# A change to a kernel

A Trainium2 kernel in raw Bass for eight cores. Each change is traced through the code before it is run; then its result is given, and at the end why.

## The inputs

From the reference program:

~~~python
D_MODEL = 1024
BATCH = 8
SEQ = 4096
DEPTH = 2
N_EVEN = (DEPTH + 1) // 2
N_ODD = DEPTH // 2
D_A = D_MODEL // 2
CONV_WIDTH = 31
CONV_PAD = CONV_WIDTH // 2
N_POOL = 4
POOL_WINDOWS = (2, 4, 8, 16)
D_B = D_MODEL // 2
G_POOL = D_B // N_POOL
N_FOURIER = 4
D_C = D_MODEL // 2
H_C = D_C // N_FOURIER
N_SGU = 4
D_D = D_MODEL // 2
H_D = D_D // N_SGU
CHUNK = 128
D_IN_EVEN = 2 * D_A + D_B
D_IN_ODD = D_C + 2 * D_D
D_MIX = D_A + D_B
D_FF = ((8 * D_MODEL // 3 + 255) // 256) * 256
EPS = 1e-6
kernel_name = "hybrid_conv_pool_fourier_sgu_encoder"
def setup_inputs(seed: int = 0) -> dict:
    key = jax.random.key(seed)
    ks = jax.random.split(key, 24)
    f32 = jnp.float32
    nrm = lambda k, shape, scale: jax.random.normal(k, shape, f32) * scale
    return {
        'x': jax.random.normal(ks[0], (BATCH, SEQ, D_MODEL), f32),
        'mix_norm_g': 1.0 + nrm(ks[1], (DEPTH, D_MODEL), 0.02),
        'ffn_norm_g': 1.0 + nrm(ks[2], (DEPTH, D_MODEL), 0.02),
        'ev_w_in': nrm(ks[3], (N_EVEN, D_MODEL, D_IN_EVEN), D_MODEL ** -0.5),
        'ev_conv_w': nrm(ks[4], (N_EVEN, CONV_WIDTH, D_A), CONV_WIDTH ** -0.5),
        'ev_conv_b': nrm(ks[5], (N_EVEN, D_A), 0.02),
        'ev_ln_g': 1.0 + nrm(ks[6], (N_EVEN, D_A), 0.02),
        'ev_ln_b': nrm(ks[7], (N_EVEN, D_A), 0.02),
        'ev_pool_w': nrm(ks[8], (N_EVEN, N_POOL, G_POOL, G_POOL), G_POOL ** -0.5),
        'ev_pool_scale': 1.0 + nrm(ks[9], (N_EVEN, N_POOL, G_POOL), 0.02),
        'ev_w_out': nrm(ks[10], (N_EVEN, D_MIX, D_MODEL), D_MIX ** -0.5),
        'od_w_in': nrm(ks[11], (N_ODD, D_MODEL, D_IN_ODD), D_MODEL ** -0.5),
        'od_fourier_w': nrm(ks[12], (N_ODD, N_FOURIER, H_C, H_C), H_C ** -0.5),
        'od_v_ln_g': 1.0 + nrm(ks[13], (N_ODD, N_SGU, H_D), 0.02),
        'od_v_ln_b': nrm(ks[14], (N_ODD, N_SGU, H_D), 0.02),
        'od_spatial_w': nrm(ks[15], (N_ODD, N_SGU, CHUNK, CHUNK), CHUNK ** -0.5),
        'od_spatial_b': 1.0 + nrm(ks[16], (N_ODD, N_SGU, CHUNK), 0.02),
        'od_w_out': nrm(ks[17], (N_ODD, D_MIX, D_MODEL), D_MIX ** -0.5),
        'ffn_w_gate': nrm(ks[18], (DEPTH, D_MODEL, D_FF), D_MODEL ** -0.5),
        'ffn_w_up': nrm(ks[19], (DEPTH, D_MODEL, D_FF), D_MODEL ** -0.5),
        'ffn_w_down': nrm(ks[20], (DEPTH, D_FF, D_MODEL), D_FF ** -0.5),
        'final_norm_g': 1.0 + nrm(ks[21], (D_MODEL,), 0.02),
    }
~~~

## The kernel

This version passes the check below. Parts that the changes do not touch are left out, as marked.

~~~python
import numpy as np
from contextlib import ExitStack
import concourse.bass as bass
import concourse.mybir as mybir
from concourse.bass_utils import run_bass_kernel_spmd
F32 = mybir.dt.float32
BF16 = mybir.dt.bfloat16
AF = mybir.ActivationFunctionType
ALU = mybir.AluOpType
S = 4096
D = 1024
DFF = 2816
NT = S // 128
NJ = DFF // 128
EPS = 1e-6
KB = 1024
NSLOT = 4
# ... lines 18 to 22 left out
    def to(self, *key):
        self.n += self.step
        self.count[key] = self.n
        return self.sem, self.step
    def at(self, *key):
        return self.sem, (self.step if self.known is None else self.known[key])
# ... lines 29 to 33 left out
    def wait_ge(self, *events):
        for sem, n in events:
            if n and self.passed.get(id(sem), 0) < n:
                self.engine.wait_ge(sem, n)
                self.passed[id(sem)] = n
# ... lines 39 to 90 left out
def program(nc, known):
# ... lines 92 to 97 left out
    wst = nc.dram_tensor("wst", [2, NJ, 128, 8, 512], BF16, kind="Internal").ap()
    parked = nc.dram_tensor("parked", [2, 128, 7, D], BF16, kind="Internal").ap()
# ... lines 100 to 111 left out
    pe, act, dve, pool, sp = [Queue(e) for e in (nc.tensor, nc.scalar, nc.vector, nc.gpsimd, nc.sync)]
# ... lines 113 to 165 left out
    wgu = [tile("wgu", 168 * KB, [NSLOT, 4, 4, 128], BF16), tile("wgu", 152 * KB, [NSLOT, 4, 4, 128], BF16)]
# ... lines 167 to 214 left out
    cast_st, sums_st, wsl_ld = landing("cast_st", 2), landing("sums_st", NSLOT), landing("wsl_ld", 3)
    park_st, park_ld = landing("park_st"), landing("park_ld")
    wo_ld, wgu_ld, wd_ld = landing("wo_ld", 4), landing("wgu_ld", NSLOT), landing("wd_ld", 4)
# ... lines 218 to 221 left out
    warmed, gain, prod, trp, utp, gv, pqm, cvm, wfm, lnt, opm, gu, dn = [signal(n) for n in (
        "warmed", "gain", "prod", "trp", "utp", "gv", "pqm", "cvm", "wfm", "lnt", "opm", "gu", "dn")]
    cm, um, vm, svm, setm, f1m, fxm, fgm = [signal(n) for n in ("cm", "um", "vm", "svm", "setm", "f1m", "fxm", "fgm")]
# ... lines 225 to 227 left out
    init, scaled, wsum, hsum, summed, hT_dve, umul, pooled, wgen, gscaled, wfv, bn, aggr, lnm, added, mul = [signal(n) for n in (
        "init", "scaled", "wsum", "hsum", "summed", "hT_dve", "umul", "pooled", "wgen", "gscaled", "wfv", "bn", "aggr", "lnm", "added", "mul")]
# ... lines 230 to 317 left out
    def op_at(c, j, lag):
        return [8 * (c + 1) + n for n in range(8) if c < 3 and
                min(NJ, max(0, (5 * n // 2 + 1 if c else 3 + 2 * n) + lag)) == j]
# ... lines 321 to 338 left out
    def tensor_engine():
# ... lines 340 to 385 left out
        def conv(i, blk):
# ... lines 387 to 396 left out
            last.then_inc(*cvm.to(i, blk))
# ... lines 398 to 412 left out
        def out_proj(l, t, part=None):
# ... lines 414 to 417 left out
            for nh in range(2):
                for kk in order if part is None else order[4 * part:4 * part + 4]:
# ... lines 420 to 422 left out
                    elif l == 0:
                        pe.wait_ge(lns.at(t // 2))
                    elif kk >= 4:
# ... lines 426 to 431 left out
        def gate_up(l, c, j, h):
            n = c * NJ + j
            t0 = c * 8 + h * 4
            for w in range(2):
                b = take(1, ("gu", l, n, h, w), (mul if w else silu).at(l, n, h))
                pe.wait_ge(wgu_ld[n % NSLOT].at(l, n), *[hT(l, t) for t in range(t0, t0 + 4)])
                for kk in range(8):
                    last = mm(ps[:, b, :], lhsT=wgu[l][:, n % NSLOT, BLOCK[w][kk // 4], kk % 4, :], rhs=BIG[:, t0:t0 + 4, kk, :],
                              start=kk == 0, stop=kk == 7)
                last.then_inc(*gu.to(l, n, h, w))
# ... lines 442 to 448 left out
        def product(l, c, j, name):
# ... lines 450 to 456 left out
            elif name == "P2":
                bank(4, ("X", l, n), summed.at(l, n, "gate 0"))
            elif name == "P7":
                bank(2 + j % 2, ("Z", l, n), summed.at(l, n, "gate 1"))
            elif name == "P6":
                pe.wait_ge(copied.at(l, n, "P1"))
            elif name == "P5":
                pe.wait_ge(copied.at(l, n, "P1 + P6"))
            elif name == "P3":
# ... lines 466 to 475 left out
        def sevenths(l, c):
            for j in range(NJ):
# ... lines 478 to 480 left out
                for t in op_at(c, j, 1):
# ... lines 482 to 486 left out
                for t in op_at(c, j, 1):
# ... lines 488 to 507 left out
        def feed_forward(l):
            for c in range(4):
# ... lines 510 to 514 left out
                for j, h in slices(c):
                    if c == 0 and h == 0 and j < 4:
                        if j < 3:
                            to_channels((l, 5 + j), hb_op(l, 5 + j), hT(l, 5 + j))
                        elif l == 0:
# ... lines 520 to 524 left out
                    if h == 1:
                        for t in op_at(c, j, 1):
# ... lines 527 to 672 left out
        def twiddles(h, groups):
            for n in groups:
# ... lines 675 to 681 left out
                last.then_inc(*fgm.to(h, n))
# ... lines 683 to 689 left out
        for i in range(NT):
# ... lines 691 to 694 left out
            elif i < 16:
# ... lines 696 to 727 left out
    def scalar_engine():
# ... lines 729 to 767 left out
        def conv_out(i, blk):
            act.wait_ge(cvm.at(i, blk))
# ... lines 770 to 793 left out
        def square_op(l, t):
            act.wait_ge(added.at(l, "op", t))
            if 4 <= t < 8:
                act.wait_ge(trp.at(l, t - 4))
            elif t >= 9 and t % 8 > 0:
                act.wait_ge(op_spill.at(l, t - 1))
            elif t >= 16 and l == 0:
                act.wait_ge(mix_st[0].at(t - 10))
            square((l, t), hb_op(l, t), row(l, "op", t))
        def square_ff(l, t):
# ... lines 804 to 806 left out
            elif t % 8 == 1 and t < 24:
                act.wait_ge(hT_dve.at(l, t + 14))
            elif l == 0:
# ... lines 810 to 820 left out
        def sevenths(l, c):
            for j in range(NJ + 1):
                n = c * NJ + j
                if j:
                    copy_out(l, c, j - 1, "P1 + P6 + P5", fourth[l, c][:], mul.at(l, n - 2, 1))
                if j < NJ:
                    copy_out(l, c, j, "P1", first[l, c][j % 2][:],
                             *([mul.at(l, n - 2, 0)] if j > 1 else [mul.at(l, n - 1 - j, 1), sums_st[3].at(l, NJ - 3)]))
                    if j == 0:
                        square_ff(l, c * 8 - 1)
                    silu_of(l, c, j, 0)
                    copy_out(l, c, j, "P1 + P6", second[l, c][j % 2][:],
                             mul.at(l, n - 2, 1) if j > 1 else
                             (park_st.at(l), prod.at(l, 2 * NJ - 1, "P4"), opm.at(l, NT - 1, None, 1))[c - 1])
                if j:
                    silu_of(l, c, j - 1, 1)
                for t in op_at(c, j, 1) if j < NJ else []:
                    square_op(l, t)
        def store_sums(l, n):
            w, s = wgu[l][:, n % NSLOT], n % NSLOT
            act.wait_ge(wsum.at(l, n, "T4"))
            nc.scalar.dma_start(out=wst[l, n][:, 4:8].rearrange("p a n -> p (a n)"),
                                in_=w.rearrange("p a k q -> p (a k q)")).then_inc(*sums_st[s].to(l, n))
        def feed_forward(l):
            for c in range(4):
                if c:
                    sevenths(l, c)
                for j, h in slices(c) if c == 0 else []:
                    n = c * NJ + j
                    if c == 0 and h == 0 and j < 3:
                        channels_out((l, 5 + j), 5 + j)
                    if h and j:
                        store_sums(l, n - 1)
                    act.wait_ge(gu.at(l, n, h, 0), *tmp_free(l, n, h))
                    activation(out=tmp[:], in_=ps[:, bank_of["gu", l, n, h, 0], :],
# ... lines 856 to 864 stand in the diff
                                    ln_norm(4 + m)
                                if j == 2 * m + 5:
                                    ln_norm(8 + m)
                if c == 0:
                    store_sums(l, NJ - 1)
                for i in range(8):
                    if l == 0 and c == 0:
                        ln_silu(LN_LATE[i])
                    if i < 7 or (l, c) == (0, 3):
                        square_ff(l, c * 8 + i)
        before = {}
        prior = None
        for l in range(2):
            for c in range(4):
                for j, h in slices(c):
                    before[l, c * NJ + j, h] = prior
                    prior = (l, c * NJ + j, h)
        def tmp_free(l, n, h):
            return [mul.at(*before[l, n, h])] if before[l, n, h] else []
        act.wait_ge(init.at("silw"))
        activation(out=silw[:, 0:2], in_=silw[:, 0:2], func=AF.Sigmoid)
        square_in(0)
        square_in(1)
        channels_out(("in", 0), 0)
        square_in(2)
        square_in(3)
        gate_half(0, 0)
        gate_half(1, 0)
        channels_out(("in", 2), 2)
        gate_half(2, 0)
        square_in(4)
        gate_half(3, 0)
# ... lines 897 to 949 left out
        for i in range(8):
            if i in (2, 4, 6):
                channels_out((0, i - 2), i - 2)
            square_op(0, i)
# ... lines 954 to 989 left out
        def twiddled(h, n):
            act.wait_ge(fgm.at(h, n))
# ... lines 992 to 1006 left out
        for i in range(NT):
# ... lines 1008 to 1011 left out
            elif i < 16:
# ... lines 1013 to 1035 left out
        for i in range(8):
            if 2 <= i < 7:
                channels_out((1, i - 2), i - 2)
            square_op(1, i)
# ... lines 1040 to 1048 left out
    def vector_engine():
        tt, stt, copy = nc.vector.tensor_tensor, nc.vector.scalar_tensor_tensor, nc.vector.tensor_copy
# ... lines 1051 to 1080 left out
        def pool_unit(f, sl, g, step):
# ... lines 1082 to 1087 left out
            if step == 0:
# ... lines 1089 to 1104 left out
                elif sl == 1:
# ... lines 1106 to 1119 left out
            elif step <= g:
# ... lines 1121 to 1125 left out
            else:
# ... lines 1127 to 1130 left out
                if at_edge:
# ... lines 1132 to 1135 left out
                    tt(out=sub[:, 0:n], in0=sub[:, 0:n], in1=BIG[:, top + e0:top + e1, 4 * hi + g, qe],
                       op=ALU.subtract).then_inc(*pooled.to(f, sl, g, "edge"))
                    dve.wait_ge(pooled.now())
                stt(out=BIG[:, top + half:top + 16, 4 + g, q0:q0 + 64], in0=a[:, 0:16 - half, 1:65], scalar=1.0 / w,
                    in1=X(half, 16, q0, q0 + 64), op0=ALU.mult,
                    op1=ALU.subtract).then_inc(*pooled.to(f, sl, g, "mean"))
                stt(out=BIG[:, top:top + half, 4 + g, q0:q0 + 64], in0=a[:, 16 - half:16, 0:64], scalar=1.0 / w,
                    in1=X(0, half, q0, q0 + 64), op0=ALU.mult,
                    op1=ALU.subtract).then_inc(*pooled.to(f, sl, g, "mean 0"))
# ... lines 1145 to 1156 left out
        def weights(i):
            if i == 0:
                dve.wait_ge(wsh_ld.at(), conv_ld.at(), hT_in(28), hT_in(29))
            elif i == 2:
                dve.wait_ge(pqm.at(7, 3))
            elif i >= 4:
                dve.wait_ge(cvm.at(i - 4, 1))
# ... lines 1164 to 1166 left out
        def ln_stat(n, part=None):
            t0, t1 = LN_GROUPS[n]
            r = n % 2
            ta, tb = (t0, t1) if part is None else (t0 + 2 * part, t0 + 2 * part + 2)
            dve.wait_ge(cvo.at(15, t0 // 16))
            if n in LN_BEFORE:
                dve.wait_ge(lroot.at(LN_BEFORE[n]), lnm.at(LN_BEFORE[n]))
            for t in range(ta, tb):
                dve.wait_ge(aggr.now())
                nc.vector.bn_stats(out=bst[:, t - t0, :], in_=z[t // 16][:, t % 16, :]).then_inc(*bn.to(t))
            dve.wait_ge(bn.now())
            for t in range(ta, tb):
                nc.vector.bn_aggr(out=mv[:, r, t - t0, :], in_=bst[:, t - t0, :]).then_inc(*aggr.to(n, t))
        def ln_shift(n):
            t0, t1 = LN_GROUPS[n]
            r, m = n % 2, t1 - t0
            dve.wait_ge(lroot.at(n))
            stt(out=rs[:, r, 1, 0:m], in0=mv[:, r, 0:m, 0], scalar=-1.0, in1=rs[:, r, 0, 0:m], op0=ALU.mult,
                op1=ALU.mult).then_inc(*lnm.to(n))
        def fold_out(g):
            dve.wait_ge(wfm.at(g, 1))
            copy(out=wo[0][:, 4 + g, 512:1024], in_=ps[:, bank_of["wf", g] + 1, :]).then_inc(*wfv.to(g))
        def gain_scaled(i, t, o):
            dve.wait_ge(gbc_ld.at(i))
            ts(out=o, in0=t[:], scalar1=RD, scalar2=None, op0=ALU.mult).then_inc(*gscaled.to(i))
        def add_op(l, t):
            b = bank_of["op", l, t]
            x = row(l, "op", t)
            dve.wait_ge(row_ld(l, "op", t), opm.at(l, t, 1 if l == 0 and t < 2 else None, 1))
            tt(out=x, in0=x, in1=flat(b), op=ALU.add).then_inc(*added.to(l, "op", t))
        def scale_op(l, t):
            g = gbc1[:] if l == 0 and t < 8 else flat(6)
            scale((l, t), hb_op(l, t), row(l, "op", t), g, gscaled.at("up" if l == 0 and t >= 8 else 1 + 2 * l))
        def add_ff(l, t):
            b = bank_of["dn", l, t]
            x = row(l, "ff", t)
            dve.wait_ge(row_ld(l, "ff", t), dn.at(l, t, 1))
            tt(out=x, in0=x, in1=flat(b), op=ALU.add).then_inc(*added.to(l, "ff", t))
        def scale_ff(l, t):
            if l == 0:
# ... lines 1207 to 1222 stand in the diff
            dve.wait_ge(*[hT(l, t) for t in range(8 * c, 8 * c + 8)])
            dve.wait_ge(gu.at(l, NJ - 1, 1, 1) if c == 1 else prod.at(l, c * NJ - 1, "P4"))
            tt(out=s[0], in0=part(1, 0), in1=part(1, 1), op=ALU.add).then_inc(*hsum.to(l, c, 0))
            tt(out=s[2], in0=part(0, 0), in1=part(1, 0), op=ALU.subtract).then_inc(*hsum.to(l, c, 2))
            dve.wait_ge(hsum.at(l, c, 0))
            tt(out=s[1], in0=s[0], in1=part(0, 0), op=ALU.subtract).then_inc(*hsum.to(l, c, 1))
            dve.wait_ge(hsum.at(l, c, 1))
            tt(out=s[3], in0=part(0, 1), in1=s[1], op=ALU.subtract).then_inc(*hsum.to(l, c, 3))
        def add_half(l, t, nh):
            x = row(l, "op", t)[:, nh * 512:(nh + 1) * 512]
            dve.wait_ge(row_ld(l, "op", t), opm.at(l, t, None, nh))
            tt(out=x, in0=x, in1=ps[:, bank_of["op", l, t, nh], :], op=ALU.add).then_inc(*added.to(l, "op", t, nh))
            added.count[l, "op", t] = added.n
        def gate_or_up(l, c, j, name, o, ready, b):
            n = c * NJ + j
            dve.wait_ge(copied.at(l, n, ready), prod.at(l, n, b))
            tt(out=o, in0=o, in1=ps[:, bank_of["X" if b == "P2" else "Z", l, n], :],
               op=ALU.add).then_inc(*summed.to(l, n, name))
        def sevenths(l, c):
            for j in range(NJ + 1):
                n = c * NJ + j
                if j:
                    gate_or_up(l, c, j - 1, "up 1", fourth[l, c][:], "P1 + P6 + P5", "P7")
                if j < NJ:
                    gate_or_up(l, c, j, "gate 0", first[l, c][j % 2][:], "P1", "P2")
                    if j == 0:
                        scale_ff(l, c * 8 - 1)
                    for t in op_at(c, j, 1):
                        add_half(l, t, 0)
                if j:
                    dve.wait_ge(silu.at(l, n - 1, 0), prod.at(l, n - 1, "P3"))
                    tt(out=gT[:, j - 1, 0:512], in0=first[l, c][(j - 1) % 2][:], in1=ps[:, bank_of["Y", l, n - 1], :],
                       op=ALU.mult).then_inc(*mul.to(l, n - 1, 0))
                    gate_or_up(l, c, j - 1, "gate 1", second[l, c][(j - 1) % 2][:], "P1 + P6", "P4")
                for t in op_at(c, j, 1) if j < NJ else []:
# ... lines 1258 to 1262 left out
                if j < NJ:
                    for t in op_at(c, j, 5):
                        turn_op(l, t)
                    for t in op_at(c, j, 2):
                        scale_op(l, t)
                if l == 0 and c == 3 and 2 <= j < 18:
                    turn_h(j - 2)
        def feed_forward(l):
            units = list(UNITS)
            def pool_next(n):
                for _ in range(n):
                    if units:
                        pool_unit(1, *units.pop(0))
            for c in range(4):
                if c:
                    sevenths(l, c)
                for j, h in slices(c) if c == 0 else []:
                    n = c * NJ + j
                    if c == 0 and h == 0 and j == 0:
                        scale_op(l, 7)
                    if c == 0 and h == 0 and j == 3 and l == 0:
                        dve.wait_ge(gscaled.at(1), *gain_after[0])
                        copy(out=flat(6), in_=gbc1[:]).then_inc(*gscaled.to("up"))
                    if c == 0 and l == 0 and j < 16:
                        dve.wait_ge(lno.at(j))
                    if c == 0 and l == 1 and 4 <= j < 12:
                        dve.wait_ge(row_st(1, "op", (7, 1, 2, 3)[(j - 4) // 2]))
                    dve.wait_ge(silu.at(l, n, h), gu.at(l, n, h, 1))
                    tt(out=gT[:, j, h * 512:(h + 1) * 512], in0=tmp[:], in1=ps[:, bank_of["gu", l, n, h, 1], :],
                       op=ALU.mult).then_inc(*mul.to(l, n, h))
                    if h == 0:
                        if l == 0 and c == 0 and j >= 11:
                            pool_next(1)
# ... lines 1296 to 1324 stand in the diff
                    turn_op(l, t)
                if c < 3:
                    activation_sums(l, c + 1)
                for i in range(8):
                    t = c * 8 + i
                    if l == 1 and t == NT - 1:
                        break
                    add_ff(l, t)
                    if i < 7 or c == 3:
                        scale_ff(l, t)
        memset(silw[:], 0.0).then_inc(*init.to("silw"))
        memset(warm[:], 0.0).then_inc(*init.to("warm"))
        memset(ones32[:], RD).then_inc(*init.to("ones32"))
        memset(onesr[:], 1.0).then_inc(*init.to("onesr"))
        scale_in(0)
        scale_in(1)
        channels_out(("in", 1), 1)
        scale_in(2)
        scale_in(3)
        channels_out(("in", 3), 3)
        value_half(0, 0)
        value_half(1, 0)
        scale_in(4)
        value_half(2, 0)
        value_half(3, 0)
        scale_in(5)
        value_half(4, 0)
        channels_out(("in", 5), 5)
        for t in range(4):
            value_half(t, 1)
        scale_in(6)
        value_half(4, 1)
# ... lines 1357 to 1394 left out
        ln_stat(0)
        ln_shift(0)
        ln_stat(1)
        ln_shift(1)
        ln_stat(2)
        ln_shift(2)
        ln_stat(3)
        for i in range(8):
            add_op(0, i)
            if i in (3, 5):
                channels_out((0, i - 2), i - 2)
            if i:
                scale_op(0, i - 1)
            if i == 0:
                ln_shift(3)
# ... lines 1410 to 1423 left out
        def v_norm(t):
            tg, ti = divmod(t, 4)
            dve.wait_ge(vroot.at(t))
            for h in range(4):
                v = vt[:, t % 8, h * 128:(h + 1) * 128]
                last = ts(out=v, in0=v, scalar1=mvo[:, tg % 2, ti, h, 0:1], scalar2=rso[:, tg % 2, ti, h:h + 1],
                          op0=ALU.subtract, op1=ALU.mult)
# ... lines 1431 to 1451 left out
        def twiddled(h, n):
            dve.wait_ge(fgm.at(h, n))
# ... lines 1454 to 1493 left out
        for i in range(8):
            add_op(1, i)
            if i:
                scale_op(1, i - 1)
# ... lines 1498 to 1505 left out
        for nh in range(2):
            o = x[:, nh * 512:(nh + 1) * 512]
            stt(out=o, in0=o, scalar=ssb[:, 0, :], in1=gfin[:, nh * 512:(nh + 1) * 512], op0=ALU.mult,
                op1=ALU.mult).then_inc(*scaled.to("last", nh))
    def gpsimd_engine():
        tt, dma = nc.gpsimd.tensor_tensor, nc.gpsimd.dma_start
        def inverse_root(key):
            s = ssb[:, key[1] % 8, :]
            pool.wait_ge(squares.at(*key), consts.at("epsd"))
            tt(out=s, in0=s, in1=epsd[:], op=ALU.add).then_inc(*sumeps.to(*key))
            pool.wait_ge(sumeps.at(*key))
            tt(out=s, in0=s, in1=cst2[:, 0, 0:1], op=ALU.pow).then_inc(*root.to(*key))
        def load_w(w, h):
            c0 = 256 * h
            dma(out=w_ev[:, w, :, c0:c0 + 256],
                in_=T["ev_w_in"][w].rearrange("k p n -> p k n")[:, :, c0:c0 + 256]).then_inc(*w_ld[2 * w + h].to("ev"))
        def load_x(t):
            dma(out=x_row(t), in_=T["x"][t]).then_inc(*x_sem(t).to(t))
        def load_w_out(l):
            for i in (4, 6, 0, 2):
                o, i_ = halves(wo[l][:, i:i + 2, :].rearrange("p k n -> p (k n)"),
                               T[("ev_w_out", "od_w_out")[l]][i:i + 2].rearrange("k b p n -> (k b) p n"))
                dma(out=o, in_=i_).then_inc(*wo_ld[i // 2].to(l))
        def ln_root(n):
            t0, t1 = LN_GROUPS[n]
            o, m = rs[:, n % 2, 0, 0:t1 - t0], t1 - t0
            pool.wait_ge(aggr.at(n, t1 - 1))
            if n in LN_BEFORE:
                pool.wait_ge(lno.at(LN_GROUPS[LN_BEFORE[n]][1] - 1))
            tt(out=o, in0=mv[:, n % 2, 0:m, 1], in1=cst2[:, 1, 0:m], op=ALU.add).then_inc(*lsum.to(n))
            pool.wait_ge(lsum.at(n))
            tt(out=o, in0=o, in1=cst2[:, 0, 0:m], op=ALU.pow).then_inc(*lroot.to(n))
# ... lines 1538 to 1557 stand in the diff
                pool.wait_ge(*[sums_st[m % NSLOT].at(l, m) for m in range(NJ - NSLOT, NJ)])
            else:
                pool.wait_ge(prod.at(l, n - 3, "P4"))
            if s == 2:
                pool.wait_ge((park_st.at(l), prod.at(l, 2 * NJ - 1, "P4"), opm.at(l, NT - 1, None, 1))[c - 1])
            dma(out=wsl[l, c][s][:].rearrange("p a k q -> p (a k q)"),
                in_=wst[l, n % NJ][:, 1:8].rearrange("p a n -> p (a n)")).then_inc(*wsl_ld[s].to(l, n))
        def fetch_down(l, j):
            if l == 0 and j >= 6:
                pool.wait_ge(lno.at(16 + j - 6))
            elif l == 0:
                pool.wait_ge(pooled.at("done", 1))
            elif 10 <= j < 18:
                pool.wait_ge(vnp.at(NT - 1))
            else:
                pool.wait_ge(fgm.at(3, 7))
            o, i = halves(wd[:, j, :], T["ffn_wd"][l, j])
            dma(out=o, in_=i).then_inc(*wd_ld[wd_group(l, j)].to(l))
# ... lines 1576 to 1595 stand in the diff
                if l == 0 and c == 3:
                    pool.wait_ge(prod.at(0, 4 * NJ - 1, "P4"), mul.at(0, 4 * NJ - 1, 1), opm.at(0, NT - 1, None, 1),
                                 hT_dve.at("mix", 15))
                    for i in range(3):
                        dma(out=w_od[:, i, :, :],
                            in_=T["od_w_in"][i].rearrange("k p n -> p k n")).then_inc(*w_ld[2 * i].to("od"))
                for t in range(c * 8, c * 8 + 8):
                    if l == 0 or t < NT - 1:
                        inverse_root(("mix" if l == 0 else "fin", t))
                    if l == 0 and c:
                        cast(1, t - 8)
                    if c == 0 and t == 6:
                        fetch_sums(l, NJ + 1)
        nc.gpsimd.memset(cst2[:, 0, :], -0.5).then_inc(*consts.to("power"))
        nc.gpsimd.memset(cst2[:, 1, :], float(EPS)).then_inc(*consts.to("eps"))
        nc.gpsimd.memset(epsd[:], float(D * EPS)).then_inc(*consts.to("epsd"))
        dma(out=ident[:], in_=T["ident"]).then_inc(*ident_ld.to())
        for t in range(1, 4):
            load_x(t)
        load_w(WG, 0)
        inverse_root(("in", 0))
        load_w(WA, 0)
        inverse_root(("in", 1))
        load_x(4)
        inverse_root(("in", 2))
        load_w(WG, 1)
        inverse_root(("in", 3))
        load_x(5)
        load_w(WA, 1)
        load_x(6)
        load_x(7)
        load_w(WP, 0)
        load_w(WP, 1)
        for t in range(4, 12):
            inverse_root(("in", t))
        for t in range(7, NT):
            if t + 5 < NT:
                inverse_root(("in", t + 5))
            cast(0, t - 8)
            if t == 9:
                o, i = halves(wsh[:].rearrange("p a b -> p (a b)"), T["ev_conv"])
                dma(out=o, in_=i).then_inc(*wsh_ld.to())
            if t == 12:
                dma(out=maskf[:], in_=T["mask"]).then_inc(*conv_ld.to())
                dma(out=brow[0:1, :], in_=T["ev_conv_b"]).then_inc(*conv_ld.to())
                dma(out=pwT[:], in_=T["ev_pool_wT"]).then_inc(*conv_ld.to())
                pool.wait_ge(gain.at())
                for v in (0, 272):
                    nc.gpsimd.memset(UT[:, :, :, v:v + 16], 0.0).then_inc(*pads.to())
        pool.wait_ge(pooled.at("done", 0), umul.at(NT - 1))
        load_w_out(0)
        for n in range(4):
# ... lines 1648 to 1656 stand in the diff
            dma(out=o, in_=T[n]).then_inc(*four_ld.to())
        for o, n in ((swT[:], "od_spatial_wT"), (sel8[0:8, :], "sel8"), (sb8[0:8, :], "od_spatial_b"),
                     (blT[0:8, :], "od_vln_b")):
            dma(out=o, in_=T[n]).then_inc(*gate_ld.to())
        def v_root(t):
            tg, ti = divmod(t, 4)
            o = rso[:, tg % 2, ti]
            pool.wait_ge(vag.at(t))
            tt(out=o, in0=mvo[:, tg % 2, ti, :, 1], in1=cst2[:, 1, 0:4], op=ALU.add).then_inc(*vsum.to(t))
            pool.wait_ge(vsum.at(t))
            tt(out=o, in0=o, in1=cst2[:, 0, 0:4], op=ALU.pow).then_inc(*vroot.to(t))
        def v_gain(t):
            pool.wait_ge(vno.at(t), vln_ld.at())
            if t >= 6:
                pool.wait_ge(svm.at(t - 6))
            tt(out=vn[:, t % 6, :], in0=vt[:, t % 8, :], in1=vln[:], op=ALU.mult).then_inc(*vnp.to(t))
        pool.wait_ge(mix_st[0].at(NT - 2), mix_st[1].at(NT - 1))
        for i in range(NT):
            if i in (16, 18):
                o, i_ = halves(gcs[:, (i - 16) // 2].rearrange("p a b -> p (a b)"), T["gcs"][(i - 16) // 2])
                dma(out=o, in_=i_).then_inc(*gcs_ld.to())
            if i >= 1:
                v_root(i - 1)
            if i >= 3:
                v_gain(i - 3)
        v_root(NT - 1)
        for t in range(NT - 3, NT):
            v_gain(t)
        pool.wait_ge(um.at(7, 3), vm.at(NT - 1))
        load_w_out(1)
        for j in range(10, 18):
# ... lines 1688 to 1696 stand in the diff
        tt(out=s0, in0=s0, in1=epsd[:], op=ALU.add).then_inc(*sumeps.to("last", 0))
        pool.wait_ge(squares.at("last", 1), sumeps.at("last", 0))
        tt(out=s1, in0=s1, in1=s0, op=ALU.add).then_inc(*sumeps.to("last", 1))
        pool.wait_ge(sumeps.at("last", 1))
        tt(out=s1, in0=s1, in1=cst2[:, 0, 0:1], op=ALU.pow).then_inc(*root.to("last"))
    def sync_engine():
        dma = nc.sync.dma_start
        def load_x(t):
            if t >= 10:
                sp.wait_ge(w_ld[2 * WP].at("ev"), w_ld[2 * WP + 1].at("ev"))
            elif t >= 8:
                sp.wait_ge(w_ld[2 * WA + 1].at("ev"))
            if t >= 8:
                sp.wait_ge(scaled.at("in", t - 8 if t < 12 else t - 4))
            dma(out=x_row(t), in_=T["x"][t]).then_inc(*x_sem(t).to(t))
        def load_edge(f):
            if f:
                sp.wait_ge(gscaled.at("up"))
            dma(out=ptmp[f][1][:], in_=T["pedge"]).then_inc(*pedge_ld.to(f))
        def load_gain(i, t):
            dma(out=t[:], in_=T["norm_g"][i]).then_inc(*gbc_ld.to(i))
        def load_row(l, kind, t):
            slot, prior = row_slot[l, kind, t], row_before[l, kind, t]
            if prior:
                sp.wait_ge(row_st(l, *prior))
                if prior[0] == "op":
                    sp.wait_ge(scaled.at(l, prior[1]))
                elif l == 0:
                    sp.wait_ge(scaled.at("mix", prior[1]))
            if kind == "ff":
                sp.wait_ge(row_st(l, "op", t))
            elif l == 1:
                for i in range(15, -1, -1):
                    sp.wait_ge(row_st(0, "ff", t // 16 * 16 + i))
            src = (xres, xr1)[l] if kind == "ff" else (T["x"], xnat)[l]
            dma(out=row(l, kind, t), in_=src[t]).then_inc(*rows[slot].to("ld", l, kind, t))
        def store_op(l, t):
            sp.wait_ge(added.at(l, "op", t))
            dma(out=(xres, xr1)[l][t], in_=row(l, "op", t)).then_inc(*rows[row_slot[l, "op", t]].to("st", l, "op", t))
        def store_ff(l, t):
            r = rows[row_slot[l, "ff", t]]
            if l == 0:
                sp.wait_ge(added.at(0, "ff", t))
                dma(out=xnat_ph[t // 16, t % 16], in_=row(0, "ff", t)).then_inc(*r.to("st", 0, "ff", t))
            else:
                sp.wait_ge(scaled.at("fin", t))
                dma(out=out[t], in_=row(1, "ff", t)).then_inc(*r.to("st", 1, "ff", t))
        def store_h(t):
            sp.wait_ge(scaled.at("mix", t))
            dma(out=hdr_ph[t // 16, t % 16], in_=hbr[:, t % 2]).then_inc(*mix_st[t % 2].to(t))
        def quarter_h(t):
            for i in range(15, -1, -1):
                u = t // 16 * 16 + i
                sp.wait_ge(mix_st[u % 2].at(u))
            sp.wait_ge(mul.at(0, 3 * NJ - 1, 1), opm.at(0, NT - 1, None, 1), prod.at(0, 3 * NJ - 1, "P4"))
            if t >= 8:
                sp.wait_ge(h_quarters[t % 8].at(t - 8))
            if t >= 16:
                sp.wait_ge(dn.at(0, NT - 1, 1))
            for q in range(4):
                dma(out=quartered(h_stage(t)[32 * q:32 * q + 32]),
                    in_=quarter(hdr[t], q)).then_inc(*h_quarters[t % 8].to(t))
        def quarter_op(l, t):
            sp.wait_ge(op_spill.at(l, t))
            if t % 8:
                sp.wait_ge(hT_dve.at(l, t - 1))
            elif t > 8 and l == 0:
                sp.wait_ge(mix_st[1].at(t - 9))
            for q in range(4):
                dma(out=quartered(hbr[32 * q:32 * q + 32, 1]),
                    in_=quarter(hop[l, t], q)).then_inc(*op_quarters.to(l, t))
# ... lines 1768 to 1773 stand in the diff
            else:
                sp.wait_ge(svo.at(NT - 1), f_act.at("g", 3, 7), f_dve.at("g", 3, 6))
            dma(out=parked[l, :, i], in_=BIG[:, 24 + i].rearrange("p k q -> p (k q)")).then_inc(*park_st.to(l))
        def unpark(l, i):
            sp.wait_ge(park_st.at(l), prod.at(l, 2 * NJ - 1, "P4"), mul.at(l, 2 * NJ - 1, 1))
            dma(out=BIG[:, 24 + i].rearrange("p k q -> p (k q)"), in_=parked[l, :, i]).then_inc(*park_ld.to(l))
        def feed_forward(l):
# ... lines 1781 to 1786 stand in the diff
                        spill_op(l, t)
                    for t in op_at(c, j, -2):
                        load_row(l, "op", t)
                    for t in op_at(c, j, 1):
                        store_op(l, t)
                    for t in op_at(c, j, 3):
                        quarter_op(l, t)
                    if l == 0 and c == 0 and j == 4:
                        load_edge(1)
                    if l == 0 and c == 0 and j == 10:
                        load_gain(2, gbc2)
                    if l == 0 and c == 3 and 1 <= j < 17:
                        quarter_h(j - 1)
                load_row(l, "ff", c * 8)
                for i in range(11):
                    t = c * 8 + i
                    if i >= 3 and l == 0:
                        store_h(t - 3)
                    if 2 <= i < 10 and (l == 0 or t - 2 < NT - 1):
                        store_ff(l, t - 2)
                    if 1 <= i < 8:
                        load_row(l, "ff", t)
                    if l == 0 and c == 0 and 1 <= i < 8:
                        park(0, i - 1)
                    if c == 1 and 1 <= i < 8:
                        unpark(l, i - 1)
        load_x(0)
        dma(out=grow[0:1, :], in_=T["norm_g"][0][0:1, :]).then_inc(*grow_ld.to())
        for t in range(8, 14):
            load_x(t)
        for t in range(7, NT):
            if t + 7 < NT:
                load_x(t + 7)
            if t == 16:
                load_edge(0)
        sp.wait_ge(pqm.at(7, 3))
        load_gain(1, gbc1)
        for t in range(5):
# ... lines 1825 to 1830 stand in the diff
        feed_forward(0)
        for t in range(16, NT):
            quarter_h(t)
        sp.wait_ge(*[c_st[i].at(28 + i) for i in range(4)])
        dma(out=ctm[:].rearrange("p g c -> p (g c)"),
            in_=cdr.rearrange("(p g) c -> p (g c)", g=32)).then_inc(*ctm_ld.to())
        sp.wait_ge(scaled.at("mix", NT - 1))
        load_gain(3, gbc3)
        sp.wait_ge(f1m.at(3, 7))
        for t in range(4):
            load_row(1, "op", t)
        sp.wait_ge(svo.at(NT - 1))
# ... lines 1843 to 1848 stand in the diff
        sp.wait_ge(gscaled.at(3))
        load_gain(4, gfin)
        feed_forward(1)
        sp.wait_ge(scaled.at("last", 0))
        dma(out=out[NT - 1][:, 0:512], in_=row(1, "ff", NT - 1)[:, 0:512]).then_inc(*last_st[0].to())
        sp.wait_ge(last_st[0].at(), *[row_st(1, "ff", t) for t in (NT - 4, NT - 3, NT - 2)])
    with es:
        tensor_engine()
        scalar_engine()
        vector_engine()
        gpsimd_engine()
        sync_engine()
    return {n: s.count for n, s in signals.items()}
def build():
    counts = program(bass.Bass("TRN2", target_bir_lowering=False), None)
    nc = bass.Bass("TRN2", target_bir_lowering=False)
    program(nc, counts)
    return nc
def _rep(v, n=128):
    return np.ascontiguousarray(np.broadcast_to(np.asarray(v, np.float32).reshape(1, -1), (n, v.size)))
def blocks(a):
    return np.ascontiguousarray(a.reshape((128, -1) + a.shape[1:]).swapaxes(0, 1)).reshape(a.shape)
def prep_inputs(inputs):
    f = lambda a: np.ascontiguousarray(np.asarray(a, dtype=np.float32))
    g = {}
    mg, fg, fin = f(inputs["mix_norm_g"]), f(inputs["ffn_norm_g"]), f(inputs["final_norm_g"])
    g["norm_g"] = np.stack([_rep(mg[0]), _rep(fg[0]), _rep(mg[1]), _rep(fg[1]), _rep(fin)], axis=0)
    def win(w, order):
        v = blocks(f(w)[0]).reshape(8, 128, 3, 512)[:, :, order]
        return np.ascontiguousarray(v.transpose(2, 0, 1, 3))
    g["ev_w_in"] = win(inputs["ev_w_in"], [2, 0, 1])
    g["od_w_in"] = win(inputs["od_w_in"], [0, 1, 2])
# ... lines 1881 to 1886 left out
    gu = np.stack([wg, wu], axis=0).transpose(1, 4, 3, 0, 2, 5).reshape(2, NJ, 128, 4, 512)
    g["ffn_wgu"] = np.ascontiguousarray(gu[:, :, :, [2, 0, 1, 3]].transpose(0, 1, 3, 2, 4))
# ... lines 1889 to 1925 left out
~~~

## The check

Each version is built for the chip and then run in the instruction-level simulator with its race detector on. The run must end, and the outputs must be finite and agree with the reference within bounds. A version can fail by a data race, a semaphore race, a deadlock, NaN or inf, wrong values, a read of memory that it has not written, or a refusal by the build. The simulator fills memory that was never written with NaN and refuses most reads of bytes that still belong to an earlier tile.

## Change 1, to the kernel above

~~~diff
--- before.py
+++ after.py
@@ -856,9 +856,10 @@
                                func=AF.Silu).then_inc(*silu.to(l, n, h))
                     if l == 0 and c == 0 and h == 0 and j in (4, 6, 8, 10):
                         ln_silu(2 + j // 2)
+                    if h == 0:
+                        for t in op_at(c, j, 2):
+                            square_op(l, t)
                     if h == 1:
-                        for t in op_at(c, j, 1):
-                            square_op(l, t)
                         if l == 0 and c == 0:
                             for m in range(4):
                                 if j == 2 * m + 2:
@@ -1207,16 +1208,6 @@
                 scale(("mix", t), hbr[:, t % 2], row(0, "ff", t), gbc2[:], gscaled.at(2))
             else:
                 scale(("fin", t), row(1, "ff", t), row(1, "ff", t), gfin[:], gscaled.at(4))
-        def weight_sums(l, n):
-            w = wgu[l][:, n % NSLOT]
-            u0, g0, g1, u1 = [w[:, i] for i in range(4)]
-            dve.wait_ge(gu.at(l, n, 1, 1))
-            tt(out=g0, in0=u0, in1=g0, op=ALU.subtract).then_inc(*wsum.to(l, n, "T1"))
-            tt(out=u0, in0=u1, in1=u0, op=ALU.subtract).then_inc(*wsum.to(l, n, "T3"))
-            dve.wait_ge(wsum.at(l, n, "T3"))
-            tt(out=u1, in0=u1, in1=g0, op=ALU.subtract).then_inc(*wsum.to(l, n, "T2"))
-            dve.wait_ge(wsum.at(l, n, "T2"))
-            tt(out=g1, in0=g1, in1=u1, op=ALU.subtract).then_inc(*wsum.to(l, n, "T4"))
         def activation_sums(l, c):
             part = lambda h, k: BIG[:, 8 * c + 4 * h:8 * c + 4 * h + 4, 4 * k:4 * k + 4, :].rearrange("p t k q -> p k t q")
             s = [hs[c][:, i].rearrange("p k (t q) -> p k t q", t=4) for i in range(4)]
@@ -1296,29 +1287,29 @@
                         if l == 0 and c == 0 and j in (4, 6, 8, 10):
                             ln_stat(6 + j // 2, 0)
                         continue
-                    weight_sums(l, n)
+                    for m in range(4) if l == 0 else []:
+                        if j == 2 * m + 2:
+                            ln_shift(4 + m)
+                        if j == 2 * m + 5:
+                            ln_shift(8 + m)
+                    for m in range(4) if l == 0 else []:
+                        if j == 2 * m + 1:
+                            ln_stat(4 + m)
+                        if j == 2 * m + 4:
+                            ln_stat(8 + m, 1)
+                    for t in op_at(c, j, 2):
+                        scale_op(l, t)
                     for t in op_at(c, j, 5):
                         turn_op(l, t)
-                    for t in op_at(c, j, 2):
-                        scale_op(l, t)
-                    for t in op_at(c, j, 1):
-                        add_op(l, t)
-                    if c == 0 and l == 0:
+                    if l == 0:
                         if j == 4:
                             for g in range(4):
                                 copy(out=hx2[:, g, :], in_=BIG[:, 24:32, 4 + g, 63]).then_inc(*pooled.to(1, "halo", g))
                             pool_start(1)
                         if j in (5, 7, 9, 10) or j >= 11:
                             pool_next(1 if j < 11 else 2)
-                        for m in range(4):
-                            if j == 2 * m + 2:
-                                ln_shift(4 + m)
-                            if j == 2 * m + 5:
-                                ln_shift(8 + m)
-                            if j == 2 * m + 1:
-                                ln_stat(4 + m)
-                            if j == 2 * m + 4:
-                                ln_stat(8 + m, 1)
+                    for t in op_at(c, j, 1):
+                        add_op(l, t)
                     if c == 0 and j == 14:
                         gain_scaled(2 if l == 0 else 4, gbc2 if l == 0 else gfin, (gbc2 if l == 0 else gfin)[:])
                 for t in op_at(c, NJ, 5):
@@ -1538,20 +1529,16 @@
         def cast(l, j):
             if 0 <= j < NJ:
                 dma(out=wst[l, j][:, 0:4], in_=T["ffn_wgu"][l, j].rearrange("a p n -> p a n")).then_inc(*cast_st[l].to())
-        def fetch(l, n):
-            if n >= NJ:
-                return
-            s = n % NSLOT
-            if n >= NSLOT:
-                pool.wait_ge(sums_st[s].at(l, n - NSLOT))
-            elif l == 0:
-                pool.wait_ge(cvm.at(2 * s + 1, 1))
-            else:
-                pool.wait_ge(fgm.at(3, 7))
-            if n < NSLOT:
-                pool.wait_ge(cast_st[l].at())
-            dma(out=wgu[l][:, s].rearrange("p a k q -> p (a k q)"),
-                in_=wst[l, n][:, 0:4].rearrange("p a n -> p (a n)")).then_inc(*wgu_ld[s].to(l, n))
+        def weight_sums(l, n):
+            w = wgu[l][:, n % NSLOT]
+            u0, g0, g1, u1 = [w[:, i] for i in range(4)]
+            pool.wait_ge(gu.at(l, n, 1, 1))
+            tt(out=g0, in0=u0, in1=g0, op=ALU.subtract).then_inc(*wsum.to(l, n, "T1"))
+            tt(out=u0, in0=u1, in1=u0, op=ALU.subtract).then_inc(*wsum.to(l, n, "T3"))
+            pool.wait_ge(wsum.at(l, n, "T3"))
+            tt(out=u1, in0=u1, in1=g0, op=ALU.subtract).then_inc(*wsum.to(l, n, "T2"))
+            pool.wait_ge(wsum.at(l, n, "T2"))
+            tt(out=g1, in0=g1, in1=u1, op=ALU.subtract).then_inc(*wsum.to(l, n, "T4"))
         def fetch_sums(l, n):
             c, s = n // NJ, n % 3
             if n < NJ + 3:
@@ -1576,20 +1563,22 @@
         def feed_forward(l):
             for c in range(4):
                 for j in range(NJ):
+                    if c == 0 and j:
+                        weight_sums(l, j - 1)
                     if c and j < NJ - 3:
                         fetch_sums(l, c * NJ + j + 3)
-                    for t in op_at(c, j, 1):
+                    for t in op_at(c, j, 1 if c else 2):
                         inverse_root((l, t))
                     for n in wd_at(l, j) if c == 0 else []:
                         fetch_down(l, n)
-                    if c == 0 and j:
-                        fetch(l, j + NSLOT - 1)
                     if l == 0 and c == 0:
                         for m in range(4):
                             if j == 2 * m + 1:
                                 ln_root(4 + m)
                             if j == 2 * m + 4:
                                 ln_root(8 + m)
+                if c == 0:
+                    weight_sums(l, NJ - 1)
                 for n in range(NJ * (c + 1), NJ * (c + 1) + 3) if c < 3 else []:
                     if c or n % 3 < 2:
                         fetch_sums(l, n)
@@ -1648,9 +1637,6 @@
             ln_root(n)
         for i in range(8):
             inverse_root((0, i))
-            if i in (0, 3):
-                fetch(0, 2 * (i // 3))
-                fetch(0, 2 * (i // 3) + 1)
         feed_forward(0)
         pool.wait_ge(dn.at(0, NT - 1, 1))
         for o, n in ((cs128[:], "cs128"), (fw[:], "od_fourier_w"), (f32m[:], "f32m")):
@@ -1688,9 +1674,6 @@
             fetch_down(1, j)
         for i in range(8):
             inverse_root((1, i))
-            if i in (0, 3):
-                fetch(1, 2 * (i // 3))
-                fetch(1, 2 * (i // 3) + 1)
         feed_forward(1)
         s0, s1 = ssb[:, 7, :], ssb[:, 0, :]
         pool.wait_ge(squares.at("last", 0))
@@ -1768,6 +1751,20 @@
         def spill_op(l, t):
             sp.wait_ge(scaled.at(l, t))
             dma(out=hop[l, t], in_=hb_op(l, t)).then_inc(*op_spill.to(l, t))
+        def fetch(l, n):
+            if n >= NJ:
+                return
+            s = n % NSLOT
+            if n >= NSLOT:
+                sp.wait_ge(sums_st[s].at(l, n - NSLOT))
+            elif l == 0:
+                sp.wait_ge(cvm.at(2 * s + 1, 1))
+            else:
+                sp.wait_ge(fgm.at(3, 7))
+            if n < NSLOT:
+                sp.wait_ge(cast_st[l].at())
+            dma(out=wgu[l][:, s].rearrange("p a k q -> p (a k q)"),
+                in_=wst[l, n][:, 0:4].rearrange("p a n -> p (a n)")).then_inc(*wgu_ld[s].to(l, n))
         def park(l, i):
             if l == 0:
                 sp.wait_ge(lns.at(LN_LATE[i // 2]), pooled.at("done", 1))
@@ -1781,6 +1778,8 @@
             for c in range(4):
                 for j in range(NJ):
                     if c == 0:
+                        if j:
+                            fetch(l, j + NSLOT - 1)
                         if l == 1 and j < 7:
                             park(1, j)
                     for t in op_at(c, j, 2):
@@ -1825,6 +1824,9 @@
             sp.wait_ge(cvm.at((9, 11, 11, 15, 15)[t], 1))
             load_row(0, "op", t)
         for i in range(8):
+            if i in (0, 3):
+                fetch(0, 2 * (i // 3))
+                fetch(0, 2 * (i // 3) + 1)
             store_op(0, i)
             if 1 <= i < 4:
                 load_row(0, "op", i + 4)
@@ -1843,6 +1845,9 @@
         for t in range(4, 7):
             load_row(1, "op", t)
         for i in range(8):
+            if i in (0, 3):
+                fetch(1, 2 * (i // 3))
+                fetch(1, 2 * (i // 3) + 1)
             store_op(1, i)
             if i == 1:
                 load_row(1, "op", 7)
~~~

### Trace

1. The hunks in order:
 - ACT `feed_forward`, c=0: `square_op` goes from h=1, lag 1 to h=0, lag 2.
 - DVE: `weight_sums` is removed. The h=1 order becomes shifts, stats, `scale_op`, `turn_op`, pooling, `add_op`.
 - Pool: `fetch` is removed and `weight_sums` arrives (slots of `wgu`, semaphore `wsum`). `inverse_root` takes lag 2 at c=0.
 - SP: `fetch` arrives (`wgu_ld`, reads `wst`), before the main loops at i=0 and 3, then at each j≥1.

2. Are the sums legal on GpSimd? All four operands are bf16 slices of `wgu` in SBUF, [128, 4, 128]; no PSUM is involved. The Trainium skill's GPSIMD page says consecutive Pool instructions are no barrier between cores, but core k keeps its own 16 partitions, and every operand here is elementwise on the same partitions.
 T1 writes g0 from u0; T3, which itself reads u0, then overwrites it, a write after a read with no wait between the two. T2 reads g0 after `pool.wait_ge(wsum.at(l, n, "T3"))`, whose count includes T1. T4 reads u1 after the wait on T2. The dependent reads are all waited for.

3. Slot cycle, n=0: PE reads slot 0 after `wgu_ld[0]`. `last.then_inc(*gu.to(l, n, h, w))` with h=1, w=1 follows all earlier matmuls, and those complete in program order. Pool waits `gu.at(l, 0, 1, 1)` and rewrites the slot. ACT waits `wsum.at(l, n, "T4")` and stores it. SP `fetch(l, 4)` at j=1 waits `sums_st[0].at(l, 0)`. Middle, n=10: slot 2, refilled by `fetch(l, 14)` at SP j=11. Last, n=21: Pool's sums come after its loop, ACT's `store_sums(l, NJ - 1)` follows, and no refill is due since `n >= NJ` returns. The chain holds.

4. What did Pool lose with `fetch`? The waits on `cast_st`, `sums_st`, `cvm` and `fgm`. `fetch_sums` reads `wst[:, 1:8]`, including cast blocks 1 to 3. For n < NJ+3 it waits `sums_st` of m=18..21, one per slot, so all 22 stores have landed. Each descends from `wsum`, `gu`, `wgu_ld` and an SP DMA issued after `sp.wait_ge(cast_st[l].at())`, which counts every cast. The cast blocks are therefore ordered too. `weight_sums(l, NJ - 1)` stands before those `fetch_sums`, so Pool does not wait for its own later work.

5. First fetches on SP: slot s at l=0 waits `cvm.at(2 * s + 1, 1)`, at l=1 `fgm.at(3, 7)`, as on Pool. Pool had also passed `pooled.at("done", 0)` and `umul.at(NT - 1)`; SP has passed `pqm.at(7, 3)` and `cvm` up to 15, and `svo.at(NT - 1)` for l=1. What lies under `wgu` is in left-out lines. The stated release conditions travelled with the function, and every `wgu_ld` increment moved to SP together.

6. Lags: c=0 gives j = 3+2n+lag for t=8+n. Lag 1 is 4..18, lag 2 is 5..19, lag 5 is 8..22. Tile 8: DVE `add_op` at j=4 h=1; ACT `square_op` at j=5 h=0; Pool root at j=5 after `weight_sums(4)`; DVE `scale_op` at j=5 h=1. Tile 15: add at 18, square at 19, scale at 19, turn at 22 in the tail. None is lost. ACT's tile 9 at j=7 waits `op_spill.at(l, 8)`, issued by SP at j=5, which needs `scale_op(8)` at DVE j=5. Acyclic.

7. Can SP's blocking fetch close a cycle? SP j waits for ACT's `store_sums(j-1)` at j h=1, which waits for Pool's j. PE at j+3 is the first user. SP then does `quarter_op(9)` at j=6, waiting `hT_dve.at(l, 8)` where t-1=8 turns on DVE at j=8? Check: t=9 has n=1, lag 3 gives j=8, and `turn_op(8)` is at j=8 before `add_op`. The first figure was wrong; the wait is on the same DVE iteration, and SP's refill at j=9 serves PE at j=12. `op_quarters` of tile 8 was issued at SP j=6. No cycle.

8. LN order, j=5: `ln_shift(8)` needs Pool's `ln_root(8)` from j=4; `ln_stat(6)` follows it; Pool's `ln_root(6)` at j=5 comes after `weight_sums(4)`. If its `lno` wait names group 8, ACT's `ln_norm(8)` at j=5 h=1 needs `store_sums(4)`, already fed, and DVE's `ln_shift(8)`, which stands before `ln_stat(6)`. At j=4 shift 5 now precedes stat 8; its root is from Pool j=3. All consistent.

9. Pooling before `add_op`, j=4: DVE runs `pool_start(1)`, then `add_op(0, 8)`. SP at j=4 runs `store_op(0, 8)`, waiting `added`, and only then `load_edge(1)`. Does `pool_start` wait `pedge_ld`? If so, DVE and SP would hold each other. Its body is left out. A wait in `pool_unit` closes safely: the first `pool_next` in c=0 is at j=5, after `add_op(8)`. The printed lines do not show the cycle.

10. Pool's `fetch_down` can wait on `pooled.at("done", 1)`, and now `weight_sums` stands behind it. A wait at Pool j can be satisfied only by DVE work before j+1 h=1, because ACT's store at j+1 h=1 precedes `silu(j+1, 1)`. Formerly the slack ran to j+2. `wd_at` and `UNITS` are left out. For the last iteration, Pool j=21 leaves only `weight_sums(21)`, whose store comes after ACT's loop, so a load at j=21 is harmless.

11. Values: the arithmetic and order of T1 to T4 are unchanged, bf16 outputs as before. `ssb[0]` is rewritten by `square_op(8)` after `added(8)`, behind `scale_op(7)` on DVE. No numeric change is seen.

12. Weighing: no printed line gives a race or wrong values. The riskiest new access is Pool's in-place rewrite of a `wgu` slot, closed by `pool.wait_ge(gu.at(l, n, 1, 1))` before it and `sums_st` behind it. The remaining risk is a deadlock through `pool_start(1)` or the tighter Pool slack, both in unseen lines. The forecast is a pass.

Verdict before the run: it passes the check (chance of passing: 64 in 100).

### Result

The version passed the check.

## Why change 1 passed

A near version deadlocked:

~~~text
DeadlockException: Deadlock detected!
simulate(): machine quiescent with 5 timeline(s) still parked — deadlock:
  Core 0: ACT waits for PL, PL waits for DVE, DVE waits for ACT.
  Core 0: ACT is stuck at I-15084 (EventSemaphore, just before kernel.py:842): wsum (Sem217) is 0 and must be >= 4. PL I-22425 (TensorTensor, kernel.py:1536) would add 1, but comes 6 instructions after I-22419, where PL is stuck; 175 more instructions would add to it.
[cut]
~~~

From that version to this one:

~~~diff
--- before.py
+++ after.py
@@ -1564,4 +1564,6 @@
             for c in range(4):
                 for j in range(NJ):
+                    if c == 0 and j:
+                        weight_sums(l, j - 1)
                     if c and j < NJ - 3:
                         fetch_sums(l, c * NJ + j + 3)
@@ -1576,6 +1578,4 @@
                             if j == 2 * m + 4:
                                 ln_root(8 + m)
-                    if c == 0 and j:
-                        weight_sums(l, j - 1)
                 if c == 0:
                     weight_sums(l, NJ - 1)
~~~

The place most easily broken is the order inside Pool's c=0 iteration. ACT at j=1, h=1 runs `store_sums(l, n - 1)`, which waits `wsum.at(l, n, "T4")`, before it issues `silu` for (1, 1). DVE's multiply waits `silu.at(l, n, h)`, and `ln_stat(4 + m)` for j=1 follows that multiply. Pool's `ln_root(4 + m)` at j=1 waits `aggr.at(n, t1 - 1)` from that same `ln_stat`.

So Pool must finish `weight_sums(l, 0)` before it reaches `ln_root(4)`. The passing version does: `weight_sums(l, j - 1)` opens the iteration and waits outside Pool only on `gu.at(l, n, 1, 1)` of the previous slice, which needs nothing from DVE or ACT in (1, 1).

The near version put the call after `ln_root`. Its message fits: `wsum` is 0 and needs 4, which is T4 of the first slice. I-22425 with 175 further adders makes 176, that is 2 × 22 × 4, so I-22425 is the first T1. Pool was stuck six instructions earlier, likely at the `aggr` wait of `ln_root(4)`; the message does not name that wait. The rule comes from the code and the message: each engine's queue stops at its first unmet wait, and ACT, Pool and DVE closed a ring.

On a chip. No chip run of this version is shown, and a pass in the simulator leaves that open.

The trace in hindsight. The forecast was right. Step 10 decided it: DVE work a Pool wait at j needs must lie before j+1, h=1. Step 8 placed `ln_root(6)` "after `weight_sums(4)`" without saying that the reverse order deadlocks.

Step 12 is too narrow in "both in unseen lines": the `wd_at` waits are unseen, but the tighter Pool slack also shows in printed lines, `ln_root(4 + m)` and `ln_stat(4 + m)` at the same j = 2m+1. It named the `wgu` rewrite only as the riskiest new access and a deadlock as the remaining risk, which is the kind of fault the near run had.

Steps 5, 9 and 10 rested partly on left-out lines. The pass settles, for the simulator, that `pool_start(1)` with `load_edge(1)` and the unseen `wd_at` waits make no hang, and that the early fetches race with nothing.

To carry over. When work that a second engine awaits moves onto another in-order queue, list every wait placed ahead of it there, and check that none needs a result that the second engine issues only after its own wait.
